# A change to a kernel

A Trainium2 kernel in raw Bass. Each change is traced through the code before it is run; then its result is given, and at the end why.

## The inputs

From the reference program:

~~~python
D_MODEL = 1024
BATCH = 1
SEQ = 256
DEPTH = 2
N_MIXERS = 3
D_FF = 2816
N_SUB = 3
EPS = 1e-6
A_HEADS = 8
A_DK = D_MODEL // A_HEADS
A_DV = D_MODEL // A_HEADS
A_CHUNK = 64
B_HEADS = 8
B_DH = D_MODEL // (2 * B_HEADS)
B_ROT = B_DH // 4
ROPE_THETA = 500000.0
Q_BLOCK = 128
C_WIDTH = 3
N_A = (DEPTH + 2) // N_MIXERS
N_B = (DEPTH + 1) // N_MIXERS
N_C = DEPTH // N_MIXERS
HEAD_DIM = 64
NSA_HEADS = 8
NSA_KV_GROUPS = 2
NSA_HPG = NSA_HEADS // NSA_KV_GROUPS
NSA_WIDTH = NSA_HEADS * HEAD_DIM
KV_WIDTH = NSA_KV_GROUPS * HEAD_DIM
CMP_BLOCK = 32
CMP_STRIDE = 16
CMP_HIDDEN = 128
SEL_BLOCK = 64
SEL_TOPK = 16
WINDOW = 512
GM_GROUPS = 8
GM_CHUNK = 128
GM_WIDTH = GM_GROUPS * HEAD_DIM
N_BRANCH = 2
ROPE_THETA_2 = 10000.0
NEG = -1e30
FORCE = 1e4
IN_SIZES = [NSA_WIDTH, 6 * KV_WIDTH, 3 * NSA_HEADS, 2 * GM_WIDTH, D_MODEL, D_MODEL]
IN_WIDTH = sum(IN_SIZES)
IN_SPLITS = np.cumsum(IN_SIZES)[:-1].tolist()
_drawn_inputs = setup_inputs
def setup_inputs(seed=0):
    out = dict(first_inputs(seed))
    for name, value in second_inputs(seed + 1).items():
        if name != "x":
            out[name + "_2"] = value
    return out
def setup_inputs(seed=0):
    import zlib
    import numpy as np
    out = dict(_drawn_inputs(seed))
    spreads = {}
    factors = {'a_onorm': 4.339,
     'b_qk_g': 5.111,
     'b_subln': 54.256,
     'cmp_pe_2': 52.242,
     'gm_ln_g_2': 61.268,
     'gm_ln_b_2': 69.567,
     'gm_bs_2': 46.308,
     'cmp_w1_2': 3.975,
     'cmp_w2_2': 3.597,
     'ffn_w_in_2': 3.253,
     'ffn_w_out_2': 3.278}
    for name, (base, spread) in spreads.items():
        noise = np.random.default_rng([zlib.crc32(name.encode()), seed]).standard_normal(out[name].shape)
        drawn = base * np.exp(spread * noise) if base else spread * noise
        out[name] = __import__('jax').numpy.asarray(drawn.astype(out[name].dtype))
    for name, factor in factors.items():
        out[name] = (out[name] * factor).astype(out[name].dtype)
    return out
~~~

## The kernel

This version passes the check below. Parts that the changes do not touch are left out, as marked.

~~~python
import math
from contextlib import ExitStack
import concourse.bass as bass
from concourse import mybir
F32 = mybir.dt.float32
F32R = mybir.dt.float32r
I32 = mybir.dt.int32
ACT = mybir.ActivationFunctionType
ALU = mybir.AluOpType
AX = mybir.AxisListType.X
P = 128
S = 256
NT = S // P
D = 1024
ND = D // P
# ... lines 16 to 19 left out
RING = 3
ADA_RING = 2
START_RING = 5
ARENA = 13312
MODS = 9 * ND
EPS = 1e-6
NEG = -1e30
NCMP = (S - 32) // 16 + 1
LAMBDA_INIT = 0.8 - 0.6 * math.exp(-0.3)
TWO_PI = 2.0 * math.pi
PI_A = 6.28125
PI_B = math.floor((TWO_PI - PI_A) * 2 ** 19) / 2 ** 19
PI_C = TWO_PI - PI_A - PI_B
C_ID = 0
# ... lines 34 to 42 stand in the diff
C_SIN = C_COS + NT * 32
C_CCOS = C_SIN + NT * 32
C_CSIN = C_CCOS + 32
C_FREQ = C_CSIN + 32
C_END = C_FREQ + 16
N_CONST = 2
# ... lines 49 to 55 stand in the diff
PIECES_C = (whole((512, 0)) + whole((1024,), 280) + whole((1816, 1304, 2328, 2840, 3352, 3864))
            + [(k0, C_IN + h * 512, 512) for h in range(2) for k0 in (0, 4)]
            + [(k0, C_OUT + h * 512, 512) for k0 in (0, 4) for h in range(2)])
class Tally:
    def __init__(self, **credits):
        self.n, self.i, self.per = dict(credits), None, {}
    def next(self, sem, by=1):
        name = label(sem)
        self.n[name] = self.n.get(name, 0) + by
        per = self.per.get(name, 0) if self.i is not None else 0
        return self.i * per + self.n[name] if per else self.n[name]
    def enter(self, i, per):
        self.i, self.per, self.before = i, {label(s): k for s, k in per}, dict(self.n)
# ... lines 69 to 76 left out
def bc(ap, shape):
    return ap.broadcast_to(shape)
def build(nc, T, out, upto=99):
    with ExitStack() as ctx:
        def sb(name, shape, dt=F32):
            return ctx.enter_context(nc.sbuf_tensor(name, shape, dt))
        def sem(name):
            return ctx.enter_context(nc.semaphore(name))
        PY = ctx.enter_context(nc.psum_tensor("PY", [P, 4, 512], F32))
        GU = ctx.enter_context(nc.psum_tensor("GU", [P, 2, 512], F32))
        TM = ctx.enter_context(nc.psum_tensor("TM", [P, 2, 512], F32))
# ... lines 88 to 94 left out
        xH = sb("xH", [P, ND, S], F32R)
        xL = sb("xL", [P, ND, S], F32R)
# ... lines 97 to 102 left out
        cst = sb("cst", [P, C_END])
        M = sb("M", [P, ARENA])
# ... lines 105 to 110 left out
        vb = sb("vb", [P, P])
# ... lines 112 to 128 left out
        modf = M[:, 0:2 * D].rearrange("p (t d s) -> p t d s", t=NT, d=ND)
        diag = M[:, 2 * D:2 * D + NT * P].rearrange("p (t s) -> p t s", t=NT)
        start_ = [M[:, ARENA - (n + 1) * PIECE:ARENA - n * PIECE] for n in range(START_RING)]
        PT = PY[:, :, :].rearrange("p (t b) (d s) -> p t (b d) s", t=NT, s=P)
        xH2 = xH[:, :, :].rearrange("p (b d) s -> p b (d s)", d=2)
# ... lines 134 to 145 stand in the diff
        vB = M[:, 6 * D:8 * D].rearrange("p (t n) -> p t n", t=NT)
        p_ = [M[:, n * D:(n + 1) * D].rearrange("p (m s) -> p m s", s=S) for n in (8, 9)]
        a_ = [M[:, (20 + n) * 512:(21 + n) * 512].rearrange("p (h s) -> p h s", s=S) for n in range(2)]
        aT = [M[:, (22 + n) * 512:(23 + n) * 512] for n in range(2)]
        rot = M[:, 24 * 512:25 * 512].rearrange("p (n t g d) -> p n t g d", n=4, t=NT, g=8)
        on_ = [M[:, n * D:(n + 1) * D] for n in range(NT)]
# ... lines 152 to 187 left out
        st8 = sb("st8", [P, 4, 32])
        GUf = GU[:, :, :].rearrange("p b n -> p (b n)")
        PAf = PY[:, 0:2, :].rearrange("p b n -> p (b n)")
        PBf = PY[:, 2:4, :].rearrange("p b n -> p (b n)")
        TMf = TM[:, :, :].rearrange("p b n -> p (b n)")
# ... lines 193 to 196 left out
        s_raw = [sem(f"s_raw{i}") for i in range(RING)]
        s_high = sem("s_high")
        s_split = sem("s_split")
        s_eaten = sem("s_eaten")
# ... lines 201 to 220 left out
        s_xh = sem("s_xh")
        s_xl = sem("s_xl")
# ... lines 223 to 230 left out
        s_ht = sem("s_ht")
        s_hh = sem("s_hh")
        s_hl = sem("s_hl")
        s_out = sem("s_out")
        s_readA = sem("s_readA")
# ... lines 236 to 244 stand in the diff
        s_o = sem("s_o")
        s_sq = sem("s_sq")
        s_hvar = sem("s_hvar")
        s_hsd = sem("s_hsd")
# ... lines 249 to 273 left out
        s_on = sem("s_on")
        s_ot = sem("s_ot")
        ADA_FIRST = 4
        MIXER_CHUNKS = (14, 15)
# ... lines 278 to 287 left out
        def _(sp):
            t = Tally()
            def load(src, words=PIECE):
                slot = t.next("piece") % RING
                sp.wait_ge(s_split, t.next(s_split))
                for g in range(2):
                    half = slice(g * words // 2, (g + 1) * words // 2)
                    sp.dma_start(raw[:, slot, half], src[:, half]).then_inc(s_raw[slot], 16)
# ... lines 296 to 315 left out
            def load_spatial(i):
                sp.dma_start(ws_, T["gm_ws"][i].rearrange("t (g s) -> t g s", s=P)).then_inc(s_gm, 16)
                for k, name in enumerate(("gm_ln_g_2", "gm_ln_b_2")):
                    sp.dma_start(ln_[:, k, :], T[name][i].unsqueeze(0).broadcast_to([P, 512])).then_inc(s_gm, 16)
# ... lines 320 to 328 stand in the diff
                        load_compression(l - 2)
                    if l > 1 and n == 7:
# ... lines 331 to 339 stand in the diff
                if n > START_RING:
                    sp.wait_ge(s_startfree, n - START_RING)
                sp.dma_start(start_[slot], T["ada_t"][2 * c + q]).then_inc(s_start[slot], 16)
            def load_cond(k):
                sp.dma_start(cond[:, :], T["cond"][k:k + 1, :].broadcast_to([P, D])).then_inc(s_cond, 16)
            def load_ada(c, q):
                v = T["ada_t"].rearrange("(c q) p n -> q p c n", q=2)
                slot = t.next("ada") % ADA_RING
                sp.wait_ge(s_adafree, t.next(s_adafree))
                sp.dma_start(ada[:, slot, :], v[q, :, bass.ds(c, 1), :].rearrange("p c n -> p (c n)")
                             ).then_inc(s_ada[slot], 16)
            def late_constants():
                sp.dma_start(cst[:, P:C_END], T["table"][:, P:C_END]).then_inc(s_late, 16)
# ... lines 353 to 393 left out
            sp.dma_start(ident, T["table"][:, C_ID:C_ID + P]).then_inc(s_const, 16)
# ... lines 395 to 418 left out
        def _(act):
            t = Tally(done=RING)
            def cut(words=PIECE, early=0):
                slot, to = t.next("piece") % RING, t.next("weights") % RING
                act.wait_ge(s_raw[slot], t.next(s_raw[slot], 32))
                act.wait_ge(s_eaten, t.next(s_eaten) - early)
                act.activation(wH[:, to, 0:words], raw[:, slot, 0:words], ACT.Copy).then_inc(s_high, 1)
# ... lines 426 to 430 left out
            def root_table():
                act.activation(st[:, 7:8], ones[:, :], ACT.Sqrt)
# ... lines 433 to 446 left out
            def norm(l, j, before):
# ... lines 448 to 451 left out
                for i in range(NT):
# ... lines 453 to 461 left out
                    def modulate(b):
                        for d in (2 * b, 2 * b + 1):
                            ins = act.activation(modf[:, i, d, :], PT[:, i, d, :], ACT.Identity,
                                                 bias=mod[:, m + d:m + d + 1], scale=scl[:, d:d + 1])
# ... lines 466 to 484 left out
            def hidden_high():
                act.wait_ge(s_ht, t.next(s_ht))
                act.activation(hH[:, :, :].rearrange("p f s -> p (f s)"), TM[:, 0, :], ACT.Copy).then_inc(s_hh, 1)
            def silu_tile(i):
                if i == 0:
                    act.wait_ge(s_up, t.next(s_up))
                else:
                    act.wait_ge(s_eaten, t.next("done", 2))
                act.activation(sh[:, 0, i, :], GU[:, i, 0:CF], ACT.Silu).then_inc(s_silu, 1)
            def high_tile(i):
                act.wait_ge(s_ht, t.next(s_ht))
                toks = slice(i * P, (i + 1) * P)
                act.activation(hHt[:, :, :] if i else hH[:, :, toks],
                               TM[:, 0, :].rearrange("p (f s) -> p f s", f=2)[:, :, toks], ACT.Copy).then_inc(s_hh, 1)
            def ffn(l, j, before):
# ... lines 500 to 520 left out
                act.activation(gT[0:rows, :], TM[0:rows, 1, 0:P], ACT.Copy).then_inc(s_grow, 1)
# ... lines 522 to 537 left out
            def head_norm(src, dst):
                act.wait_ge(s_o, t.next(s_o))
                act.activation(dst, src, ACT.Square).then_inc(s_sq, 1)
            def head_root(n):
                act.wait_ge(s_hvar, t.next(s_hvar))
                act.activation(st8[:, 1, 0:n], st8[:, 0, 0:n], ACT.Sqrt).then_inc(s_hsd, 1)
            def evacuate(dst, src, func=ACT.Copy):
                act.wait_ge(s_eaten, t.next("done", 2))
                act.activation(dst, src, func).then_inc(s_readA, 1)
            def chained(instruction):
                instruction.then_inc(s_act, 1)
                act.wait_ge(s_act, t.next(s_act))
# ... lines 550 to 595 stand in the diff
                act.activation(xH2[:, b, :], PY[:, b, :], ACT.Copy).then_inc(s_xh, 1)
            def exponentials(u, width):
                act.wait_ge(s_max, t.next(s_max))
                for m in range(4):
                    ins = act.activation(p_[u % 2][:, m, 0:width], p_[u % 2][:, m, 0:width], ACT.Exp,
                                         bias=stu[:, u % 2, m:m + 1], accum_out=stu[:, u % 2, 4 + m:5 + m])
                ins.then_inc(s_exp, 1)
            def weights_out(u, width):
                act.wait_ge(s_at, t.next(s_at))
                act.activation(aT[u % 2][:, 0:width], TM[:, u % 2, 0:width], ACT.Copy).then_inc(s_aT, 1)
            def diff():
# ... lines 607 to 612 left out
                for c in range(4):
                    banks = GUf if c % 2 == 0 else PAf
                    act.wait_ge(s_eaten, t.next("done", 2))
                    act.activation(sq_, banks, ACT.Square).then_inc(s_sq, 1)
# ... lines 617 to 619 left out
                    act.wait_ge(s_ot, t.next(s_ot))
                    dst = (qT if c < 2 else kT)[:, 4 * (c % 2):4 * (c % 2) + 4, :].rearrange("p h s -> p (h s)")
                    act.activation(dst, TMf, ACT.Copy).then_inc(s_aT, 1)
# ... lines 623 to 641 left out
            def turned(dst, src):
                act.wait_ge(s_ot, t.next(s_ot))
                act.activation(dst, src, ACT.Copy).then_inc(s_aT, 1)
            def nsa(l):
# ... lines 646 to 649 left out
                act.wait_ge(s_ot, t.next(s_ot))
                src = TMf.rearrange("p (j g q n two) -> p j two n g q", j=2, g=2, q=16, two=2)
# ... lines 652 to 744 left out
        def _(dve):
            t = Tally(done=RING)
            def chained(instruction):
                instruction.then_inc(s_dve, 1)
                dve.wait_ge(s_dve, t.next(s_dve))
            def cut(words=PIECE):
                slot, to = t.next("piece") % RING, t.next("weights") % RING
                dve.wait_ge(s_high, t.next(s_high))
                dve.tensor_tensor(wL[:, to, 0:words], raw[:, slot, 0:words], wH[:, to, 0:words],
                                  ALU.subtract).then_inc(s_split, 1)
# ... lines 755 to 772 left out
            def ada_store(c, free, count):
                dve.wait_ge(free, count)
                at = 4 * c
# ... lines 776 to 798 left out
            def chunk(c):
                ada_products(0)
                ada_products(1)
                ada_store(c, s_adafree, t.next(s_adafree, 2))
# ... lines 803 to 855 left out
            def hidden_low():
                dve.wait_ge(s_hh, t.next(s_hh))
                dve.tensor_tensor(hL[:, :, :].rearrange("p f s -> p (f s)"), TM[:, 0, :],
                                  hH[:, :, :].rearrange("p f s -> p (f s)"), ALU.subtract).then_inc(s_hl, 1)
            def hidden_tile(i):
                dve.wait_ge(s_silu, t.next(s_silu))
                dve.tensor_tensor(sh[:, 1, i, :], sh[:, 0, i, :], GU[:, i, CF:2 * CF], ALU.mult).then_inc(s_h, 1)
            def low_tile(i):
                dve.wait_ge(s_hh, t.next(s_hh))
                toks = slice(i * P, (i + 1) * P)
                dve.tensor_tensor(hLt[:, :, :] if i else hL[:, :, toks],
                                  TM[:, 0, :].rearrange("p (f s) -> p f s", f=2)[:, :, toks],
                                  hHt[:, :, :] if i else hH[:, :, toks], ALU.subtract).then_inc(s_hl, 1)
# ... lines 869 to 911 left out
            def head_norm(src, groups, width, spread, sq):
                dve.wait_ge(s_sq, t.next(s_sq))
                chained(dve.tensor_reduce(st8[:, 2, 0:groups], sq, AX, ALU.add))
                dve.tensor_scalar(st8[:, 0, 0:groups], st8[:, 2, 0:groups], 1.0 / width, EPS,
                                  ALU.mult, ALU.add).then_inc(s_hvar, 1)
                dve.wait_ge(s_hsd, t.next(s_hsd))
                chained(dve.reciprocal(st8[:, 3, 0:groups], st8[:, 1, 0:groups]))
                chained(dve.tensor_tensor(spread, src, bc(st8[:, 3, 0:groups].unsqueeze(2), [P, groups, width]),
                                          ALU.mult))
# ... lines 921 to 954 stand in the diff
                    mask = cst[:, C_LEVEL + (n - 1) * P:C_LEVEL + n * P].bitcast(I32)
                    ins = dve.copy_predicated(att, bc(mask.unsqueeze(1), [P, 8, P]), src)
                else:
# ... lines 958 to 1014 stand in the diff
            def lambda_and_angles():
                prod = wrap[:, :, :, :].rearrange("p a t n -> p (a t n)")
                for n in range(2):
                    at = 2 * P + n * P
                    chained(dve.tensor_tensor(vb2[:, at:at + 64], vb2[:, at:at + 64], vb2[:, at + 64:at + P], ALU.mult))
                    chained(dve.tensor_reduce(lam[:, n:n + 1], vb2[:, at:at + 64], AX, ALU.add))
# ... lines 1021 to 1039 left out
            def mask_and_max(u, tile, banks):
                dve.wait_ge(s_score, t.next(s_score))
                src, dst, width = banks.rearrange("p (m s) -> p m s", s=S), p_[u % 2], P * (tile + 1)
# ... lines 1043 to 1072 left out
            def diff():
# ... lines 1074 to 1076 left out
                q4 = qk_.rearrange("p (t g n) -> p t g n", t=NT, n=64)
                shape = [P, NT, 8, 8]
                for c in range(4):
                    banks = GUf if c % 2 == 0 else PAf
# ... lines 1081 to 1114 left out
            def keys_rotated(src, branch):
                x4 = src.rearrange("p t (g n) -> p t g n", g=2)
                shape, d = [P, NT, 2, 32], kd_[:, branch]
# ... lines 1118 to 1135 left out
            def nsa(l):
# ... lines 1137 to 1174 left out
                shape = [NCMP, 2, 32]
# ... lines 1176 to 1205 left out
                at = 2 * ND + 12 * ND + (l - 2) * 8
# ... lines 1207 to 1266 left out
            def out_norm(tile):
                by_head = lambda a: a.rearrange("p (g n) -> p g n", n=P)
# ... lines 1269 to 1314 left out
        def _(pe):
# ... lines 1316 to 1372 left out
            def down_last(i):
                a = slice(i * P, (i + 1) * P)
                for h in range(2):
# ... lines 1376 to 1380 left out
                    ins.then_inc(s_eaten if i and h else s_y, 1)
# ... lines 1382 to 1385 left out
            def ffn(l, j):
# ... lines 1387 to 1397 left out
                pe.wait_ge(s_split, t.next(s_split))
# ... lines 1399 to 1401 left out
                token_tile(GU[:, 1, :], 0, slot, 1).then_inc(s_eaten, 1)
# ... lines 1403 to 1411 left out
                pe.transpose(TM[0:rows, 1, 0:P], gcol[:, 0:rows], ident).then_inc(s_gt, 1)
# ... lines 1413 to 1418 left out
                pe.wait_ge(s_split, t.next(s_split))
                token_tile(GU[:, 0, :], 1, ups, 0).then_inc(s_up, 1)
                pe.wait_ge(s_split, t.next(s_split))
# ... lines 1422 to 1425 left out
                token_tile(GU[:, 1, :], 1, ups, 1).then_inc(s_eaten, 1)
                pe.wait_ge(s_split, t.next(s_split))
# ... lines 1428 to 1431 left out
                down_tile(1, downs, False).then_inc(s_eaten, 1)
                pe.wait_ge(s_hl, t.next(s_hl))
                down_last(1)
            def token_tile(bank, q, slot, i, width=512, tiles=(0, ND - 1)):
                for k in range(4):
                    d = 4 * q + k
                    a, b = slice(i * P, (i + 1) * P), slice(k * width, (k + 1) * width)
                    ins = times_three([bank], xH[:, d, a], xL[:, d, a], [wH[:, slot, b]], [wL[:, slot, b]],
                                      d == tiles[0], d == tiles[1])
                return ins
            def by_token(banks, q, width=512, tiles=(0, ND - 1)):
                slot = t.next("piece") % RING
# ... lines 1444 to 1453 stand in the diff
                        o = banks[:, n * S:(n + 1) * S]
                        pe.matmul(o, wH[:, slot, w], xH[:, d, :], start=(d == 0 and n % 2 == 0), stop=False,
                                  skip_group_check=True)
# ... lines 1457 to 1463 stand in the diff
                slots = [t.next("piece") % RING for _ in range(2)]
                for i in range(NT):
                    for h in range(2):
                        if i == 0:
# ... lines 1468 to 1533 stand in the diff
                banks = (PAf if double and u % 2 else PBf).rearrange("p (m s) -> p m s", s=S)
                if u > double:
                    pe.wait_ge(s_scored, t.next(s_scored))
                for n, h in enumerate(heads):
                    for c in range(2):
                        r = slice(c * 64, (c + 1) * 64)
# ... lines 1540 to 1549 left out
            def diff():
                norm_and_first()
                A, B = [GU[:, i, :] for i in range(NT)], [PY[:, i, :] for i in range(NT)]
                keys = lambda h: kT[:, h, :]
                heads = lambda u: (2 * (u % 4), 2 * (u % 4) + 1)
                for c in range(1, 6):
                    if c > 1:
                        pe.wait_ge(s_readD, t.next(s_readD))
# ... lines 1558 to 1563 left out
                pe.wait_ge(s_readA, t.next(s_readA, 2))
                scores(1, 0, keys, heads(1))
                for u in range(8):
# ... lines 1567 to 1570 left out
                    if u == 4:
                        pe.wait_ge(s_readD, t.next(s_readD))
# ... lines 1573 to 1578 left out
                    if u % 4 == 3:
                        ins.then_inc(s_o, 1)
                t.next(s_scored, 2)
                pe.wait_ge(s_readD, t.next(s_readD))
                pe.wait_ge(s_on, t.next(s_on, 2))
                for d in range(ND):
                    for i in range(NT):
                        ins = pe.transpose(PYt[:, d, i * P:(i + 1) * P], on_[i][:, d * P:(d + 1) * P], ident)
                    if d % 2:
                        ins.then_inc(s_ot, 1)
                pe.wait_ge(s_xl, t.next(s_xl, 4))
# ... lines 1590 to 1608 left out
            def nsa(l):
                norm_and_first()
                A, B = [GU[:, i, :] for i in range(NT)], [PY[:, i, :] for i in range(NT)]
                def chunk(banks, width=512):
                    for q in range(2):
                        by_token([b[:, 0:width] for b in banks], q, width)
# ... lines 1615 to 1665 left out
                for i in range(NT):
                    for h in range(4):
                        for c in range(2):
                            r = slice(c * 64, (c + 1) * 64)
                            at = 64 * i + 16 * h
# ... lines 1671 to 1691 left out
                for u in range(8):
# ... lines 1693 to 1696 left out
                    for m in range(4):
                        for k in range(tile + 1):
                            dst = TMf[:, (2 * m + k) * P:(2 * m + k + 1) * P] if tile else \
# ... lines 1700 to 1702 left out
                    if 1 <= u <= 6:
                        if u % 2:
                            pe.wait_ge(s_readA, t.next(s_readA))
# ... lines 1706 to 1714 left out
                    if u % 4 == 3:
                        ins.then_inc(s_o, 1)
                pe.wait_ge(s_scored, t.next(s_scored))
                pe.wait_ge(s_readA, t.next(s_readA, 3))
                turn_tiles(PBf, lambda i, d: yo_[:, i, d * P:(d + 1) * P])
                pe.wait_ge(s_xl, t.next(s_xl, 2))
# ... lines 1721 to 1727 left out
                pe.wait_ge(s_xl, t.next(s_xl))
# ... lines 1729 to 1732 left out
                pe.wait_ge(s_xl, t.next(s_xl))
                project_last(1)
            pe.sem_inc(s_eaten, RING)
# ... lines 1736 to 1745 left out
def table():
    import numpy as np
    a = np.zeros((P, C_END), np.float32)
    p = np.arange(P)
# ... lines 1750 to 1756 stand in the diff
                                                       & (p[:, None] // m % 2 == 0) & (p[None, :] // m % 2 == 1))
    ends = np.arange(NCMP) * 16 + 31
    token = np.arange(S)
    seen = (ends[None, :] <= token[:, None]).reshape(NT, P, NCMP).transpose(1, 0, 2).reshape(P, -1)
    a[:, C_CMPM:C_CMPM + NT * NCMP] = seen
    a[:, C_CMPN:C_CMPN + NT * NCMP] = np.where(seen, 0.0, NEG)
    inv = np.float32(1.0) / (10000.0 ** (np.arange(0, 64, 2) / 64)).astype(np.float32)
    for at, f in ((C_COS, np.cos), (C_SIN, np.sin)):
        v = f((token.astype(np.float32)[:, None] * inv[None, :]).astype(np.float64))
        a[:, at:at + NT * 32] = v.reshape(NT, P, 32).transpose(1, 0, 2).reshape(P, -1)
    for at, f in ((C_CCOS, np.cos), (C_CSIN, np.sin)):
# ... lines 1768 to 1813 left out
~~~

## The check

Each version is built for the chip and then run in the instruction-level simulator with its race detector on. The run must end, and the outputs must be finite and agree with the reference within bounds. A version can fail by a data race, a semaphore race, a deadlock, NaN or inf, wrong values, a read of memory that it has not written, or a refusal by the build. The simulator fills memory that was never written with NaN and refuses most reads of bytes that still belong to an earlier tile. The race detector takes semaphore waits and drains, with what follows from them, as order. Queue order serves between TensorE's matmuls and transposes, except in the row-tile case below; on another engine it does not order a compute instruction's write after an earlier compute instruction's read, whatever the distance. It also counts as data races, when nothing orders them, two engines on one PSUM bank and 32-partition quadrant, reads included; two matmuls from different row tiles of one tiling mode into one bank and quadrant; and two Pool instructions in which different Q7 cores both read or both write the same 16 partitions, the cores being counted from each operand's start partition. A wait on an engine's compute instruction covers its earlier compute instructions. Most reads of SBUF or PSUM bytes last written under another tensor's name are refused, padding included.

## Change 1, to the kernel above

~~~diff
--- before.py
+++ after.py
@@ -34,9 +34,8 @@
 C_ZERO = C_ID + P
 C_CAUSAL = C_ZERO + P
 C_TRIL = C_CAUSAL + P
-C_SCAN = C_TRIL + P
 NLEVEL = 7
-C_LEVEL = C_SCAN + 4 * S
+C_LEVEL = C_TRIL + P
 C_CMPM = C_LEVEL + NLEVEL * P
 C_CMPN = C_CMPM + NT * NCMP
 C_COS = C_CMPN + NT * NCMP
@@ -49,7 +48,7 @@
 N_LATE = 6
 def whole(order, width=512):
     return [(k0, lo, width) for lo in order for k0 in (0, 4)]
-PIECES_A = whole((2 * D, D, 0, 2 * D + 512, 3 * D, 3 * D + 512, D + 512, 512)) + [
+PIECES_A = whole((2 * D, D, 0, D + 512, 512, 3 * D, 2 * D + 512, 3 * D + 512)) + [
     (k0, 4 * D + lo, 512) for k0 in (0, 4) for lo in (0, 512)]
 PIECES_B = whole([h * 512 for h in range(6)]) + whole([3 * D + h * 512 for h in range(2)])
 C_IN, C_OUT = 4376, 4376 + D
@@ -134,12 +133,15 @@
         xL2 = xL[:, :, :].rearrange("p (b d) s -> p b (d s)", d=2)
         ident = cst[:, C_ID:C_ID + P]
         shf = sh[:, :, :, :].rearrange("p a t f -> p (a t f)")
-        k_, q_, b_ = (M[:, n * D:(n + 1) * D] for n in range(3))
-        E = [M[:, n * D:(n + 1) * D] for n in (3, 4, 5)]
-        att = M[:, 6 * D:7 * D].rearrange("p (h s) -> p h s", s=P)
-        attX = M[:, 7 * D:7 * D + 512].rearrange("p (h s) -> p h s", s=P)
-        v_ = M[:, 7 * D + 512:9 * D + 512].rearrange("p (t n) -> p t n", t=NT)
-        g_ = M[:, 9 * D + 512:11 * D + 512].rearrange("p (t n) -> p t n", t=NT)
+        keys_ = [M[:, n * D:(n + 1) * D] for n in (0, 3)]
+        query_ = [M[:, n * D:(n + 1) * D] for n in (1, 4)]
+        total_ = query_
+        swept_ = [M[:, n * D:(n + 1) * D] for n in (2, 5)]
+        keep_ = M[:, 6 * D:7 * D]
+        att = M[:, 7 * D:8 * D].rearrange("p (h s) -> p h s", s=P)
+        attX = M[:, 8 * D:8 * D + 512].rearrange("p (h s) -> p h s", s=P)
+        v_ = M[:, 8 * D + 512:10 * D + 512].rearrange("p (t n) -> p t n", t=NT)
+        g_ = M[:, 10 * D + 512:12 * D + 512].rearrange("p (t n) -> p t n", t=NT)
         qk_, sq_ = M[:, 0:D], M[:, D:2 * D]
         qT = M[:, 2 * D:4 * D].rearrange("p (h s) -> p h s", s=S)
         kT = M[:, 4 * D:6 * D].rearrange("p (h s) -> p h s", s=S)
@@ -236,9 +238,7 @@
         s_readD = sem("s_readD")
         s_key = sem("s_key")
         s_sigq = sem("s_sigq")
-        s_ln = sem("s_ln")
-        s_expo = sem("s_expo")
-        s_decay = sem("s_decay")
+        s_first = sem("s_first")
         s_z = sem("s_z")
         s_gram = sem("s_gram")
         s_sel = sem("s_sel")
@@ -320,9 +320,9 @@
             def load_mixer(w, pieces, l):
                 at = 0
                 for n, (k0, lo, width) in enumerate(pieces):
-                    if l == 0 and n == 16:
-                        load_ada(MIXER_CHUNKS[0], 0)
-                        load_ada(MIXER_CHUNKS[0], 1)
+                    if l == 0 and n in (3, 6):
+                        load_ada(MIXER_CHUNKS[n // 6], 0)
+                        load_ada(MIXER_CHUNKS[n // 6], 1)
                     if n == 10:
                         gate_in(l, 1)
                     if l > 1 and n == 4:
@@ -331,9 +331,6 @@
                         load_spatial(l - 2)
                     load(w[:, at:at + 4 * width], 4 * width)
                     at += 4 * width
-                if l == 0:
-                    load_ada(MIXER_CHUNKS[1], 0)
-                    load_ada(MIXER_CHUNKS[1], 1)
             def load_start(c, q):
                 n = t.next("start")
                 slot = n % START_RING
@@ -550,46 +547,49 @@
             def high_out(dst, src):
                 act.wait_ge(s_ot, t.next(s_ot))
                 act.activation(dst, src, ACT.Copy).then_inc(s_xh, 1)
+            def key(grp):
+                act.wait_ge(s_eaten, t.next("done", 2))
+                if grp:
+                    act.wait_ge(s_z, 1)
+                act.activation(keys_[grp], PAf, ACT.Sigmoid, scale=-1.0)
+                act.activation(keep_, PAf, ACT.Sigmoid).then_inc(s_key, 1)
+            def query(grp):
+                act.wait_ge(s_eaten, t.next("done", 2))
+                act.activation(query_[grp], GUf, ACT.Silu).then_inc(s_sigq, 1)
             def hgrn():
                 norm(0, 1, "ffn")
                 cut()
                 evacuate(v_[:, :, 0:512], GU[:, :, :])
                 cut()
                 cut()
-                for grp in range(2):
-                    forget, query = (GUf, PAf) if grp else (PAf, GUf)
-                    act.wait_ge(s_eaten, t.next("done", 2))
-                    act.activation(k_, forget, ACT.Sigmoid, scale=-1.0)
-                    act.activation(E[0], forget, ACT.Abs).then_inc(s_key, 1)
-                    if grp == 0:
-                        cut()
-                    act.wait_ge(s_eaten, t.next("done", 2))
-                    act.activation(E[1], query, ACT.Sigmoid).then_inc(s_sigq, 1)
-                    if grp == 0:
-                        cut()
-                    act.wait_ge(s_key, t.next(s_key))
-                    chained(act.activation(E[0], E[0], ACT.Exp, scale=-1.0))
-                    act.activation(E[0], E[0], ACT.Ln, bias=1.0).then_inc(s_ln, 1)
-                    if grp == 0:
-                        cut()
-                        cut()
-                        evacuate(v_[:, :, 512:D], PY[:, 0:2, :])
-                    for n in range(9):
-                        if n < 8:
-                            act.wait_ge(s_expo, t.next(s_expo))
-                            e = E[(n + 1) % 3]
-                            act.activation(e, e, ACT.Exp).then_inc(s_decay, 1)
-                        if grp == 0 and n < 6 or grp == 1 and n in (6, 8):
-                            cut()
-                        if grp == 0 and n == 3:
-                            evacuate(g_[:, :, 0:512], GU[:, :, :], ACT.Silu)
-                        if grp == 0 and n == 5:
-                            evacuate(g_[:, :, 512:D], PY[:, 0:2, :], ACT.Silu)
-                    head_norm(TMf, E[0])
-                    head_root(8)
-                    high_out(xH[:, 4 * grp:4 * grp + 4, :].rearrange("p d s -> p (d s)"), GUf if grp else PBf)
-                cut()
-                cut()
+                key(0)
+                cut()
+                cut()
+                query(0)
+                cut()
+                cut()
+                key(1)
+                cut()
+                cut()
+                query(1)
+                cut()
+                cut()
+                head_norm(GUf, keys_[0])
+                evacuate(g_[:, :, 0:512], PY[:, 0:2, :], ACT.Silu)
+                cut()
+                head_root(8)
+                cut()
+                evacuate(v_[:, :, 512:D], PY[:, 0:2, :])
+                cut()
+                high_out(xH[:, 0:4, :].rearrange("p d s -> p (d s)"), GUf)
+                cut()
+                evacuate(g_[:, :, 512:D], PY[:, 0:2, :], ACT.Silu)
+                cut()
+                root_table()
+                head_norm(GUf, keys_[1])
+                head_root(8)
+                cut()
+                high_out(xH[:, 4:8, :].rearrange("p d s -> p (d s)"), TMf)
                 t.next("done", 4)
             def high_bank(b):
                 act.wait_ge(s_ot, t.next(s_ot))
@@ -921,34 +921,26 @@
             def low_out(dst, src, high):
                 dve.wait_ge(s_xh, t.next(s_xh))
                 dve.tensor_tensor(dst, src, high, ALU.subtract).then_inc(s_xl, 1)
-            def exponents(n, e):
-                if n < 8:
-                    m = 1 << (n - 1)
-                    b4, e4 = (a.rearrange("p (g two m) -> p g two m", two=2, m=m) for a in (b_, e))
-                    shape = [P, 4 * S // (2 * m), m]
-                    ref = bc(b4[:, :, 0, m - 1:m], shape)
-                    if m < 64:
-                        dve.tensor_tensor(e4[:, :, 1, :], b4[:, :, 1, :], ref, ALU.subtract)
-                    else:
-                        dve.tensor_copy(e4[:, :, 1, :], b4[:, :, 1, :])
-                    dve.tensor_tensor(e4[:, :, 0, :], ref, b4[:, :, 0, :], ALU.subtract).then_inc(s_expo, 1)
-                    return
-                b4, e4 = (a.rearrange("p (h c m) -> p h c m", h=4, c=4) for a in (b_, e))
-                chained(dve.tensor_tensor(e4[:, :, 0:2, :], bc(b4[:, :, 0:2, 63:64], [P, 4, 2, 64]), b4[:, :, 0:2, :],
-                                          ALU.subtract))
-                chained(dve.tensor_copy(e4[:, :, 2:4, :], b4[:, :, 2:4, :]))
-                dve.tensor_tensor(e4[:, :, 0, :], e4[:, :, 0, :], bc(b4[:, :, 1, 63:64], [P, 4, 64]), ALU.add)
-                dve.tensor_tensor(e4[:, :, 3, :], e4[:, :, 3, :], bc(b4[:, :, 2, 63:64], [P, 4, 64]),
-                                  ALU.add).then_inc(s_expo, 1)
-            def decayed(n, e):
+            def blocks(a, m):
+                return a.rearrange("p (g two m) -> p g two m", two=2, m=m)
+            def total(grp, n):
+                return keep_ if n == 0 else total_[grp][:, D - (D >> (n - 1)):D - (D >> n)]
+            def double(grp, n):
+                f = total(grp, n - 1).rearrange("p (g two) -> p g two", two=2)
+                chained(dve.tensor_tensor(total(grp, n), f[:, :, 0], f[:, :, 1], ALU.mult))
+            def sweep(grp, n):
                 m = 1 << (n - 1)
-                dve.wait_ge(s_decay, t.next(s_decay))
-                e4, q4, k4 = (a.rearrange("p (g two m) -> p g two m", two=2, m=m) for a in (e, q_, k_))
-                dve.tensor_tensor(e4[:, :, 1, :], e4[:, :, 1, :], q4[:, :, 1, :], ALU.mult)
-                dve.tensor_tensor(e4[:, :, 0, :], e4[:, :, 0, :], k4[:, :, 0, :], ALU.mult).then_inc(s_z, 1)
-            def select(n):
-                dve.wait_ge(s_gram, t.next(s_gram))
-                src = (PBf if n % 2 == 0 else TMf).rearrange("p (h s) -> p h s", s=P)
+                f = total(grp, n - 1).rearrange("p (g two) -> p g two", two=2)
+                q4, k4 = blocks(swept_[grp], m), blocks(keys_[grp], m)
+                shape = [P, 4 * S // (2 * m), m]
+                dve.tensor_tensor(q4[:, :, 1, :], q4[:, :, 1, :], bc(f[:, :, 0:1], shape), ALU.mult)
+                dve.tensor_tensor(k4[:, :, 0, :], k4[:, :, 0, :], bc(f[:, :, 1:2], shape), ALU.mult).then_inc(s_z, 1)
+            def first_sweep(grp):
+                dve.wait_ge(s_key, t.next(s_key))
+                dve.wait_ge(s_sigq, t.next(s_sigq))
+                dve.tensor_tensor(swept_[grp], query_[grp], keep_, ALU.mult).then_inc(s_first, 1)
+            def select(grp, n):
+                src = (TMf if (9 * grp + n) % 2 else PBf).rearrange("p (h s) -> p h s", s=P)
                 if n == 0:
                     ins = dve.tensor_tensor(att, src, bc(ident.unsqueeze(1), [P, 8, P]), ALU.mult)
                 elif n < 8:
@@ -958,57 +950,85 @@
                     ins = dve.tensor_copy(attX, src[:, 0:4, :])
                 ins.then_inc(s_sel, 1)
                 dve.wait_ge(s_sel, t.next(s_sel))
+            def level(grp, n):
+                dve.wait_ge(s_gram, t.next(s_gram))
+                if n == 1:
+                    double(grp, 1)
+                if 1 <= n < 8:
+                    sweep(grp, n)
+                if 2 <= n < 7:
+                    double(grp, n)
+                select(grp, n)
+            def by_head(a):
+                return a.rearrange("p (g n) -> p g n", n=P)
+            def square_sums(grp):
+                dve.wait_ge(s_sq, t.next(s_sq))
+                chained(dve.tensor_reduce(st8[:, 2, 0:8], by_head(keys_[grp]), AX, ALU.add))
+                dve.tensor_scalar(st8[:, 0, 0:8], st8[:, 2, 0:8], 1.0 / P, EPS, ALU.mult, ALU.add).then_inc(s_hvar, 1)
+            def normed(grp):
+                dve.wait_ge(s_hsd, t.next(s_hsd))
+                chained(dve.reciprocal(st8[:, 3, 0:8], st8[:, 1, 0:8]))
+                chained(dve.tensor_tensor(by_head(swept_[grp]), by_head(GUf), bc(st8[:, 3, 0:8].unsqueeze(2), [P, 8, P]),
+                                          ALU.mult))
+            def weighed(grp):
+                o = by_head(swept_[grp])
+                chained(dve.tensor_tensor(o, o, bc(vb[:, 0:P].unsqueeze(1), [P, 8, P]), ALU.mult))
+                o = swept_[grp].rearrange("p (t n) -> p t n", t=NT)
+                dve.tensor_tensor(o, o, g_[:, :, grp * 512:(grp + 1) * 512], ALU.mult).then_inc(s_on, 1)
             def hgrn():
                 dve.wait_ge(s_late, N_LATE * 16)
                 cut()
-                cut()
-                cut()
-                for grp in range(2):
-                    forget, query = (GUf, PAf) if grp else (PAf, GUf)
-                    dve.wait_ge(s_key, t.next(s_key))
-                    dve.tensor_scalar(b_, forget, 0.0, None, ALU.min).then_inc(s_readD, 1)
-                    if grp == 0:
-                        cut()
-                    dve.wait_ge(s_sigq, t.next(s_sigq))
-                    dve.tensor_tensor(q_, E[1], query, ALU.mult).then_inc(s_readD, 1)
-                    dve.wait_ge(s_readD, t.next(s_readD, 2))
-                    if grp == 0:
-                        cut()
-                    dve.wait_ge(s_ln, t.next(s_ln))
-                    chained(dve.tensor_tensor(E[1], b_, E[0], ALU.subtract))
-                    chained(dve.tensor_tensor_scan(b_, cst[:, C_SCAN:C_SCAN + 4 * S], E[1], 0.0, ALU.mult, ALU.add))
-                    if grp == 0:
-                        cut()
-                        cut()
-                    for n in range(9):
-                        if n < 8:
-                            exponents(n + 1, E[(n + 1) % 3])
-                        if n:
-                            decayed(n, E[n % 3])
-                            select(n - 1)
-                        if grp == 0 and n < 6 or grp == 1 and n == 7:
-                            cut()
-                    select(8)
-                    if grp == 1:
-                        cut()
-                    by_head = lambda a: a.rearrange("p (g n) -> p g n", n=P)
-                    head_norm(by_head(TMf), 8, P, by_head(q_), by_head(E[0]))
-                    chained(dve.tensor_tensor(by_head(q_), by_head(q_), bc(vb[:, 0:P].unsqueeze(1), [P, 8, P]),
-                                              ALU.mult))
-                    by_tile = q_.rearrange("p (t n) -> p t n", t=NT)
-                    dve.tensor_tensor(by_tile, by_tile, g_[:, :, grp * 512:(grp + 1) * 512], ALU.mult
-                                      ).then_inc(s_on, 1)
-                    if grp == 1:
-                        chunk(MIXER_CHUNKS[0])
-                    d = slice(4 * grp, 4 * grp + 4)
-                    low_out(xL[:, d, :].rearrange("p d s -> p (d s)"), GUf if grp else PBf,
-                            xH[:, d, :].rearrange("p d s -> p (d s)"))
+                chunk(MIXER_CHUNKS[0])
+                cut()
+                cut()
+                chunk(MIXER_CHUNKS[1])
+                cut()
+                cut()
+                first_sweep(0)
+                cut()
+                level(0, 0)
+                cut()
+                level(0, 1)
+                cut()
+                level(0, 2)
+                level(0, 3)
+                cut()
+                level(0, 4)
+                level(0, 5)
+                cut()
+                level(0, 6)
+                first_sweep(1)
+                level(0, 7)
+                cut()
+                level(0, 8)
+                dve.wait_ge(s_o, t.next(s_o))
+                level(1, 0)
+                square_sums(0)
+                level(1, 1)
+                normed(0)
+                cut()
+                level(1, 2)
+                weighed(0)
+                level(1, 3)
+                cut()
+                level(1, 4)
+                level(1, 5)
+                level(1, 6)
+                cut()
+                low_out(xL[:, 0:4, :].rearrange("p d s -> p (d s)"), GUf, xH[:, 0:4, :].rearrange("p d s -> p (d s)"))
+                level(1, 7)
+                cut()
+                level(1, 8)
+                cut()
+                square_sums(1)
+                normed(1)
+                weighed(1)
+                cut()
+                low_out(xL[:, 4:8, :].rearrange("p d s -> p (d s)"), TMf, xH[:, 4:8, :].rearrange("p d s -> p (d s)"))
+                t.next(s_o)
                 t.next(s_ot, 2)
                 t.next(s_on, 2)
                 t.next(s_readA, 4)
-                cut()
-                cut()
-                chunk(MIXER_CHUNKS[1])
             def low_bank(b):
                 dve.wait_ge(s_xh, t.next(s_xh))
                 dve.tensor_tensor(xL2[:, b, :], PY[:, b, :], xH2[:, b, :], ALU.subtract).then_inc(s_xl, 1)
@@ -1444,10 +1464,8 @@
                 pe.wait_ge(s_split, t.next(s_split))
                 token_tile(banks[0], q, slot, 0, width, tiles)
                 token_tile(banks[1], q, slot, 1, width, tiles).then_inc(s_eaten, 1)
-            def by_channel(banks, q):
-                slot = t.next("piece") % RING
-                pe.wait_ge(s_split, t.next(s_split))
-                for k in range(4):
+            def channel_part(banks, q, slot, ks):
+                for k in ks:
                     d = 4 * q + k
                     for n in range(4):
                         w = slice(k * 512 + n * P, k * 512 + (n + 1) * P)
@@ -1457,7 +1475,11 @@
                         pe.matmul(o, wH[:, slot, w], xL[:, d, :], start=False, stop=False, skip_group_check=True)
                         ins = pe.matmul(o, wL[:, slot, w], xH[:, d, :], start=False, stop=(d == ND - 1),
                                         skip_group_check=True)
-                ins.then_inc(s_eaten, 1)
+                return ins
+            def by_channel(banks, q):
+                slot = t.next("piece") % RING
+                pe.wait_ge(s_split, t.next(s_split))
+                channel_part(banks, q, slot, range(4)).then_inc(s_eaten, 1)
             def project(q, h):
                 by_token([PY[:, 2 * i + h, :] for i in range(NT)], q)
             def project_last(q):
@@ -1468,66 +1490,109 @@
                             pe.wait_ge(s_split, t.next(s_split))
                         token_tile(PY[:, 2 * i + 1, :] if q is None else PY[:, 2 * i + h, :], h if q is None else q,
                                    slots[h], i).then_inc(s_eaten if i else s_y, 1)
+            def gram(grp, n):
+                if n == 0:
+                    pe.wait_ge(s_first, t.next(s_first))
+                if n > 1:
+                    pe.wait_ge(s_z, t.next(s_z))
+                at = 9 * grp + n
+                if at > 1:
+                    pe.wait_ge(s_sel, at - 1)
+                dst, kk, qq = (a.rearrange("p (h s) -> p h s", s=P) for a in (
+                    TMf if (9 * grp + n) % 2 else PBf, keys_[grp], swept_[grp] if n else query_[grp]))
+                for h in range(8 if n < 8 else 4):
+                    if n < 8:
+                        ins = pe.matmul(dst[:, h, :], kk[:, h, :], qq[:, h, :], start=True, stop=True)
+                    else:
+                        ins = pe.matmul(dst[:, h, :], kk[:, 2 * h, :], qq[:, 2 * h + 1, :], start=True, stop=True)
+                ins.then_inc(s_gram, 1)
+            def attend(grp):
+                pe.wait_ge(s_sel, 9 * (grp + 1))
+                for h in range(4):
+                    c = slice((4 * grp + h) * P, (4 * grp + h + 1) * P)
+                    pe.matmul(GU[:, 0, h * P:(h + 1) * P], att[:, 2 * h, :], v_[:, 0, c], start=True, stop=True)
+                    pe.matmul(GU[:, 1, h * P:(h + 1) * P], att[:, 2 * h + 1, :], v_[:, 1, c], start=True, stop=False)
+                    ins = pe.matmul(GU[:, 1, h * P:(h + 1) * P], attX[:, h, :], v_[:, 0, c], start=False, stop=True)
+                ins.then_inc(s_o, 1)
+            def turn_heads(grp, dst):
+                pe.wait_ge(s_on, t.next(s_on))
+                for h in range(4):
+                    for i in range(NT):
+                        ins = pe.transpose(dst[:, h * S + i * P:h * S + (i + 1) * P],
+                                           swept_[grp][:, i * 512 + h * P:i * 512 + (h + 1) * P], ident)
+                ins.then_inc(s_ot, 1)
             def hgrn():
                 norm_and_first()
-                A, B = [GU[:, i, :] for i in range(NT)], [PY[:, i, :] for i in range(NT)]
+                B = [PY[:, i, :] for i in range(NT)]
+                def open_piece():
+                    slot = t.next("piece") % RING
+                    pe.wait_ge(s_split, t.next(s_split))
+                    return slot
                 by_channel(PAf, 0)
                 by_channel(PAf, 1)
                 pe.wait_ge(s_readA, t.next(s_readA))
                 by_channel(GUf, 0)
                 by_channel(GUf, 1)
-                pe.wait_ge(s_readD, t.next(s_readD))
-                by_token(B, 0)
-                by_token(B, 1)
-                for grp in range(2):
-                    if grp == 1:
-                        pe.wait_ge(s_readD, t.next(s_readD, 2))
-                    for n in range(9):
-                        if n:
-                            pe.wait_ge(s_z, t.next(s_z))
-                        if n > 1:
-                            pe.wait_ge(s_sel, t.next(s_sel))
-                        dst = (PBf if n % 2 == 0 else TMf).rearrange("p (h s) -> p h s", s=P)
-                        e = E[n % 3].rearrange("p (h s) -> p h s", s=P)
-                        kk, qq = (k_.rearrange("p (h s) -> p h s", s=P), q_.rearrange("p (h s) -> p h s", s=P)
-                                  ) if n == 0 else (e, e)
-                        for h in range(8 if n < 8 else 4):
-                            if n < 8:
-                                ins = pe.matmul(dst[:, h, :], kk[:, h, :], qq[:, h, :], start=True, stop=True)
-                            else:
-                                ins = pe.matmul(dst[:, h, :], kk[:, 2 * h, :], qq[:, 2 * h + 1, :],
-                                                start=True, stop=True)
-                        ins.then_inc(s_gram, 1)
-                        if grp == 0 and n < 8:
-                            if n == 0:
-                                pe.wait_ge(s_readD, t.next(s_readD))
-                            if n == 2:
-                                pe.wait_ge(s_readA, t.next(s_readA))
-                            if n == 4 or n == 6:
-                                pe.wait_ge(s_readA, t.next(s_readA))
-                            if n < 4:
-                                by_token(A if n < 2 else B, n % 2)
-                            else:
-                                by_channel(GUf if n < 6 else PAf, n % 2)
-                    pe.wait_ge(s_sel, t.next(s_sel, 2))
-                    for h in range(4):
-                        c = slice((4 * grp + h) * P, (4 * grp + h + 1) * P)
-                        pe.matmul(TM[:, 0, h * P:(h + 1) * P], att[:, 2 * h, :], v_[:, 0, c], start=True, stop=True)
-                        pe.matmul(TM[:, 1, h * P:(h + 1) * P], att[:, 2 * h + 1, :], v_[:, 1, c],
-                                  start=True, stop=False)
-                        ins = pe.matmul(TM[:, 1, h * P:(h + 1) * P], attX[:, h, :], v_[:, 0, c],
-                                        start=False, stop=True)
-                    ins.then_inc(s_o, 1)
-                    if grp == 1:
-                        pe.wait_ge(s_xl, t.next(s_xl))
-                        project(0, 0)
-                        project(0, 1)
-                    pe.wait_ge(s_on, t.next(s_on))
-                    for h in range(4):
-                        for i in range(NT):
-                            ins = pe.transpose((GUf if grp else PBf)[:, h * S + i * P:h * S + (i + 1) * P],
-                                               q_[:, i * 512 + h * P:i * 512 + (h + 1) * P], ident)
-                    ins.then_inc(s_ot, 1)
+                pe.wait_ge(s_key, t.next(s_key))
+                by_channel(PAf, 0)
+                gram(0, 0)
+                slot = open_piece()
+                channel_part(PAf, 1, slot, (0, 1))
+                gram(0, 1)
+                channel_part(PAf, 1, slot, (2, 3)).then_inc(s_eaten, 1)
+                gram(0, 2)
+                pe.wait_ge(s_sigq, t.next(s_sigq))
+                slot = open_piece()
+                channel_part(GUf, 0, slot, (0, 1))
+                gram(0, 3)
+                channel_part(GUf, 0, slot, (2, 3)).then_inc(s_eaten, 1)
+                gram(0, 4)
+                slot = open_piece()
+                channel_part(GUf, 1, slot, (0, 1))
+                gram(0, 5)
+                channel_part(GUf, 1, slot, (2, 3)).then_inc(s_eaten, 1)
+                gram(0, 6)
+                pe.wait_ge(s_key, t.next(s_key))
+                slot = open_piece()
+                token_tile(B[0], 0, slot, 0)
+                gram(0, 7)
+                token_tile(B[1], 0, slot, 1).then_inc(s_eaten, 1)
+                gram(0, 8)
+                slot = open_piece()
+                token_tile(B[0], 1, slot, 0)
+                gram(1, 0)
+                pe.wait_ge(s_sigq, t.next(s_sigq))
+                attend(0)
+                token_tile(B[1], 1, slot, 1).then_inc(s_eaten, 1)
+                gram(1, 1)
+                pe.wait_ge(s_readA, t.next(s_readA))
+                slot = open_piece()
+                token_tile(B[0], 0, slot, 0)
+                gram(1, 2)
+                token_tile(B[1], 0, slot, 1).then_inc(s_eaten, 1)
+                gram(1, 3)
+                slot = open_piece()
+                token_tile(B[0], 1, slot, 0)
+                gram(1, 4)
+                token_tile(B[1], 1, slot, 1).then_inc(s_eaten, 1)
+                gram(1, 5)
+                turn_heads(0, GUf)
+                pe.wait_ge(s_readA, t.next(s_readA))
+                slot = open_piece()
+                token_tile(B[0], 0, slot, 0)
+                gram(1, 6)
+                token_tile(B[1], 0, slot, 1).then_inc(s_eaten, 1)
+                gram(1, 7)
+                slot = open_piece()
+                token_tile(B[0], 1, slot, 0)
+                gram(1, 8)
+                token_tile(B[1], 1, slot, 1).then_inc(s_eaten, 1)
+                pe.wait_ge(s_xl, t.next(s_xl))
+                attend(1)
+                pe.wait_ge(s_readA, t.next(s_readA))
+                project(0, 0)
+                project(0, 1)
+                turn_heads(1, TMf)
                 pe.wait_ge(s_xl, t.next(s_xl))
                 project_last(1)
             def scores(u, tile, keys, heads, queries=qT, double=True):
@@ -1750,7 +1815,6 @@
     a[:, C_ID:C_ID + P] = np.eye(P)
     a[:, C_CAUSAL:C_CAUSAL + P] = np.where(p[None, :] <= p[:, None], 0.0, NEG)
     a[:, C_TRIL:C_TRIL + P] = p[None, :] <= p[:, None]
-    a[:, C_SCAN:C_SCAN + 4 * S] = np.arange(4 * S) % 64 != 0
     for n in range(NLEVEL):
         m = 1 << n
         a[:, C_LEVEL + n * P:C_LEVEL + (n + 1) * P] = ((p[:, None] // (2 * m) == p[None, :] // (2 * m))
~~~

### Trace

1. The hunks in order.
 - Constants: `C_SCAN` goes and `C_LEVEL` moves down; the table writer loses the same block.
 - `PIECES_A`: the order becomes v0, forget0, query0, forget1, query1, g0, v1, g1, each as k0 = 0 then 4, followed by four output pieces.
 - Views of `M`: `keys_`, `query_`/`total_`, `swept_`, `keep_`, `att`, `attX`, `v_`, `g_`.
 - Semaphores: `s_ln`, `s_expo` and `s_decay` go; `s_first` arrives.
 - Loader: the mixer `load_ada` calls move to n = 3 and n = 6.
 - ACT: `key`, `query`, a new `hgrn`.
 - DVE: `total`, `double`, `sweep`, `first_sweep`, `select`, `level`, the norm helpers, a new `hgrn`.
 - PE: `channel_part`, `gram`, `attend`, `turn_heads`, a new `hgrn` using PY, GU and TM.

2. Space and constants. `g_` ends at 12 * 1024 = 12288, inside `ARENA` = 13312. `C_LEVEL` and the table both follow the names, so the removed block leaves no hole. Views are disjoint apart from `total_ = query_`, which is intended.

3. Piece counts. PE takes p1–p2 in `norm_and_first`, p3–p6 in four `by_channel` calls, p7, then nine `open_piece` calls for p8–p16, and p17–p20 in the projections. Old ACT and DVE each had 17 `cut` calls in `hgrn`. New ACT: 1+2+2+2+2+2 = 11, then six more, 17. New DVE: 5 before `first_sweep(0)` and 12 after, 17. The counts agree, so three pieces are cut before, and the k-th cut in `hgrn` is piece 3+k. Cutting p needs p-3 pieces eaten.

4. Does the opening deadlock? PE reaches `gram(0, 0)` with p7 eaten. `first_sweep(0)` needs `s_key` 1 and `s_sigq` 1, which need p4 and p6 eaten, and DVE's cut of p8, which needs p5 eaten. Both precede it. `gram(0, 2)` needs `s_z` 1 and `s_sel` 1; DVE cuts p9 and p10 first, needing p7 eaten. It moves.

5. Is `keep_` overwritten early? `key(1)` waits for `s_z` 1, put on the second multiply of `sweep(0, 1)`. `first_sweep(0)` and `double(0, 1)` come earlier on DVE, and a wait on a compute instruction covers earlier compute instructions. `total(0, 1)` overwrites `query_[0]` columns 0:512 only after `s_gram` 2, hence after `gram(0, 0)` read it. Both places are closed.

6. Gram banks. Index at = 9*grp+n alternates PBf and TMf, and `pe.wait_ge(s_sel, at - 1)` covers the select of at-2, the last reader of that bank. For at = 9, `s_sel` 8 is select 7, a TMf read. For at = 17, `s_sel` 16 is select 15, TMf again. The `s_z` count: seven sweeps per group against seven waits, so `gram(1, 2)` waits for 8, made by `sweep(1, 1)`. The levels hold.

7. GU. `attend(0)` follows `s_sigq` 2, so `query(1)` has read GUf; it also waits for `s_sel` 9. DVE waits for `s_o` before `level(1, 0)` rewrites `att`. `turn_heads(0, GUf)` waits for `s_on`, which covers `normed(0)`. `attend(1)` waits for `s_xl`, behind both high and low copies. In `weighed(0)` the read of `g_` is covered by `s_hsd`, since ACT evacuates g0 before `head_root`. GU is ordered.

8. PY banks 0 and 1. g0 goes in after `s_key` 2, v1 after `s_readA` 2, g1 after `s_readA` 3, projections after `s_readA` 4. Each wait matches the evacuation before it. No bank conflict appears.

9. Who else uses `xH`? `token_tile` reads `xH[:, d, a]` and `xL[:, d, a]` with `d = 4 * q + k`; this is the normalised input to every input projection. `high_out(xH[:, 0:4, :]...)` overwrites its first four blocks with head outputs. Question: are all input pieces finished by then? In the old program the whole of group 0's `by_token`/`by_channel` calls came before group 0's transposes. In the new PE program `turn_heads(0, GUf)` stands before these lines:
 `slot = open_piece()`, `token_tile(B[0], 0, slot, 0)`, `gram(1, 6)`, `token_tile(B[1], 0, slot, 1).then_inc(s_eaten, 1)`.
 That piece is p15, the k0 = 0 half of g1: q = 0, so d = 0, 1, 2, 3, exactly the blocks overwritten.

10. What does ACT wait for before that write? Its order is: cut p16 (13 eaten), `evacuate(v_[:, :, 512:D], ...)` (14 eaten), cut p17 (14 eaten), then `high_out`, which waits for `s_ot`. That `s_ot` increment is on the last transpose of `turn_heads(0, GUf)`, before p15 in PE order. None of these waits covers p15's matmuls, whose increment is the fifteenth. After the v1 evacuation, `s_readA` 3 releases PE into p15 while ACT proceeds to cut p17 and then write `xH`. Could p17's cut hide the need? It demands only p14. So PE reads of `xH` blocks 0–3 and the ACT write are unordered.

11. Does the low half close it? `low_out(xL[:, 0:4, :])` follows `level(1, 6)`, which waits for `s_gram` of `gram(1, 6)`. That covers p15's first token tile but not `token_tile(B[1], 0, slot, 1)`, issued after it. The `s_xh` wait adds nothing about p15. The `xL` write is therefore also unordered against the second tile's reads. The later `s_xl` wait protects what follows it, the projections among them, not p15's reads. p16 reads d = 4–7, and group 1's writes of those blocks come behind `attend(1)` and the second turn, so it is clear.

12. Remaining places. The loader's ada pair at n = 3 precedes p4 and the pair at n = 6 precedes p7; DVE runs `chunk` after p4 and after p6, so the slot is freed in time. `turn_heads(1, TMf)` follows `s_sel` 18 through `attend(1)`. The tail `project` calls use p17 and p18, both split before `level(1, 8)`. No hang appears in the printed order.

13. Weighing. The waits balance, so a hang is unlikely. The early overwrite of `xH` and `xL` blocks 0–3 is unordered with p15's reads on every schedule; it may also corrupt g1, but the race detector would report the unordered accesses first. A data race on SBUF is the expected failure.

Verdict before the run: it fails with a data race (chance of passing: 4 in 100).

### Result

The version failed with a data race.

~~~text
RaceCondition: Single-core race (core 0)
WRITE(xH) without proper synchronization with prior op READ(xH) which is PE instruction #1535, but this WRITE is only synchronized with PE instructions through #1533.
Prior Instruction I-7037 :  PE Matmult out=[dt.float32@PY_set:[[2048, 128], [1, 512]]] in=[dt.float32r@wL_set+4096:[[6144, 128], [1, 512]], dt.float32r@xH_set:[[2048, 128], [1, 128]]] start_tensor_calc=False stop_tensor_calc=False tile_size=(128, 128) tile_position=(0, 0) 
[cut]
~~~

## Trying a fix

Steps 9 and 10 found this; step 11 adds `xL`. PE read #1535, block 0 of `xH` into `PY` bank 0, fits p15's first tile; the write's PE order ends at #1533, likely the last transpose. `s_ot` must follow p15's second tile. The message is cut.

~~~diff
--- before.py
+++ after.py
@@ -1577,5 +1577,4 @@
                 token_tile(B[1], 1, slot, 1).then_inc(s_eaten, 1)
                 gram(1, 5)
-                turn_heads(0, GUf)
                 pe.wait_ge(s_readA, t.next(s_readA))
                 slot = open_piece()
@@ -1583,4 +1582,5 @@
                 gram(1, 6)
                 token_tile(B[1], 0, slot, 1).then_inc(s_eaten, 1)
+                turn_heads(0, GUf)
                 gram(1, 7)
                 slot = open_piece()
~~~

`s_ot` now comes after both tiles of p15, so `high_out` is ordered behind every read of blocks 0–3, and `low_out` inherits that through `s_xh`. No count changes. The new risk is a cycle, but p15 and `gram(1, 6)` need only work that ACT and DVE issue before these copies, and `gram(1, 7)` needs `level(1, 6)`, which precedes `low_out`. A fault hidden in left-out lines remains possible. Chance of passing: 87 in 100.

The patched version passed the check.

The run confirms that moving `turn_heads(0, GUf)` behind p15's second tile removes the reported race, and that this order ends with right values; it was not run on a chip. The patch cures the fault and gives up only the turn's place ahead of p15. "`s_ot` must follow p15's second tile" is too strong: an ACT wait for fifteen eaten pieces before `high_out` would also order the write. That #1533 is the last transpose remains a guess, since the message does not name that instruction.

## Why change 1 failed

The rule comes from the check: a wait on an engine's compute instruction covers that engine's earlier compute instructions, and nothing issued later. Before the change, every input piece, group 1's gate included, was issued before or inside group 0's level loop, ahead of its transposes, so the same `s_ot` wait covered every input read of blocks 0 to 3. The Trainium skill's architecture page calls unsynchronised access to the same memory by independent engines a real hazard, so a chip could feed head outputs into the gate projection (not run).

The trace in hindsight. Steps 9 and 10 decided it, and the result and the passing patch bear them out. The recount of cuts (17 on ACT and 17 on DVE, pieces 4 to 20), gram waits and gate evacuations agrees. Step 2 has one false number: `g_` is `M[:, 10 * D + 512:12 * D + 512]`, so it ends at 12800, not 12288; that is still inside `ARENA`, and its finding stands. The `xL` fault of step 11 is not named by the message; the printed code supports it for the second token tile. Step 13 is too wide for `xL`: by step 11, the wait for `gram(1, 6)` orders the first tile's reads before that write. The patched version does not have it, because `low_out` waits for `s_xh`, behind transposes that now follow that tile. The failing run stopped at the race and so did not test the no-hang finding of step 12; the patched version, with one call moved, ran to its end.

To carry over. When reads of a buffer are interleaved with a stage that overwrites it in place, list the reads issued after the instruction that releases the writer, and check that one of the writer's waits, direct or through another engine, covers the last read of the bytes it overwrites.
